# Token pooling, MLP, state-space block, second MLP, final normalisation

A Trainium2 kernel in raw Bass, and a series of changes to it. Each change is traced through the code, then its result is given.

The kernel runs 512 tokens through a pooling layer, an MLP, a grouped state-space block, a second MLP and a final normalisation, with features on partitions and the residual in `h`. Weight units stream in on the sync queue; the scalar engine rounds them into `whi`, the pool engine forms the remainder in `wlo`, and the tensor engine accumulates three products per tile in PSUM banks. The vector engine drains those banks, applies the normalising factors and adds into `h`. Counting semaphores such as `wt_used`, `lo_ready`, `acc_drained` and `h_done` order the five engines. At the end, sums of squares become a per-token factor in `r_tok`, which diagonal matrices and matmuls with `ones` spread over all partitions before `hg` is scaled and stored.

## The inputs

The reference program's inputs, by name, type and shape:

~~~text
x: float32 [1, 512, 1024]
norm_mix_g: float32 [2, 1024]
norm_mlp_g: float32 [2, 1024]
pool_w: float32 [1, 4, 256, 256]
pool_b: float32 [1, 1024]
pool_scale: float32 [1, 1024]
ssm_w_in: float32 [1, 1024, 5152]
ssm_conv_w: float32 [1, 4, 3072]
ssm_conv_b: float32 [1, 3072]
ssm_dt_bias: float32 [1, 32]
ssm_a_log: float32 [1, 32]
ssm_d: float32 [1, 32]
ssm_norm_g: float32 [1, 2048]
ssm_w_out: float32 [1, 2048, 1024]
mlp_w1: float32 [2, 1024, 4096]
mlp_w2: float32 [2, 4096, 1024]
final_g: float32 [1024]
~~~

## The kernel

This version passes the check below. Parts that the changes do not touch are left out, as marked.

~~~python
from contextlib import ExitStack
import concourse.bass as bass
from concourse import mybir
from concourse.alu_op_type import AluOpType as ALU
F32 = mybir.dt.float32
F32R = mybir.dt.float32r
BF16 = mybir.dt.bfloat16
ACT = mybir.ActivationFunctionType
P = 128
TOK = 512
D_MODEL = 1024
KD = D_MODEL // P
D_FF = 4096
WINDOWS = (2, 4, 8, 16)
REACH = 16
HEADS, HD, GROUPS, CHUNKS, CONV_K = 32, 64, 4, 4, 4
HPG = HEADS // GROUPS
GT = HPG * HD // P
D_INNER = HEADS * HD
CONVS = GT + 2
EPS = 1e-5
N_SOFT = 7
U_POOL = 0
U_MLP0 = 2
BLK = 16
U_SSM = U_MLP0 + 64
PER_GROUP = GT + CONVS
SLOTS = 1 + 4 * PER_GROUP + 16
U_OUT = U_SSM + 1 + 4 * PER_GROUP
U_MLP1 = U_OUT + 16
UNITS = U_MLP1 + 64
A_MLP0 = 2
A_SSM = A_MLP0 + 48
A_OUT = A_SSM + 1 + 4 * PER_GROUP
A_MLP1 = A_OUT + 24
COLS = {}
_at = 0
for _name, _n in (("g0", 8), ("g1", 8), ("g2", 8), ("g3", 8), ("gf", 8), ("pool_b", 8),
                  ("pool_scale", 8), ("conv_w", 96), ("conv_b", 24), ("norm_g", 16), ("skip", 16),
                  ("dt_bias", 32), ("a_log", 32)):
    COLS[_name] = _at
    _at += _n
N_PARAMS = _at
CHUNK_AFTER = {3: 0, 5: 1, 7: 2, 9: 3}
FALL_IN = {1: 0, 2: 1, 4: 2, 6: 3}
TIMES_CB_IN = {4: 1, 6: 2, 8: 3}
T_TOKEN, T_LATE_TOKEN = 1, 2
T_STAT, T_SPREAD = 3, 6
T_STAT_END, T_SPREAD_END = 12, 14
T_OUT = GT + 8
def slot_of(g, t):
    return 7 + PER_GROUP * g + t
def conv_slot(n):
    g, q = divmod(n, CONVS)
    return 1 + q if g == 0 else slot_of(g - 1, GT + q)
def slots(g):
    return PER_GROUP if g < GROUPS - 1 else GT + 16
def half_acc(t):
    return slot_of(GROUPS - 1, T_OUT) + 2 * (t - T_OUT)
def build(nc, xt, x_tok, pooling, weights, params, consts, out_t):
    ctx = ExitStack()
    with ctx:
        sem = lambda name: ctx.enter_context(nc.semaphore(name))
# ... lines 64 to 125 left out
        cd, _ = sb("chunk_decay", [P, CHUNKS * HEADS])
        diag = sq[:, GT - 1, :]
        acs_f, _ = sb("a_cs_feature", [HEADS, TOK], F32, o_sq)
        eacs_f, _ = sb("exp_a_cs_feature", [HEADS, TOK], F32, o_sq + TOK * 4)
        assert at[0] <= nc.sbuf_usable_end, (at[0], nc.sbuf_usable_end)
        acs_dram = nc.dram_tensor("acs_scratch", [GROUPS, CHUNKS, HPG, P], F32).ap()
        eacs_dram = nc.dram_tensor("eacs_scratch", [GROUPS, CHUNKS, HPG, P], F32).ap()
        bank = [ctx.enter_context(nc.psum_tensor(f"bank{i}", [P, TOK], F32)) for i in range(8)]
        acc = bank[0:2]
        acc3 = bank[0:3]
        b_misc, b_yd, b_yo, b_st, b_stat = bank[3], bank[4], bank[5], bank[6], bank[7]
        XT_BANK = (b_yd, b_yo, b_st, b_misc)
        x_landed = [sem(f"x_landed{m}") for m in range(KD)]
        xtok_landed = [sem(f"x_token_landed{c}") for c in range(CHUNKS)]
        pools_landed = sem("pooling_matrices_landed")
        sum_ready = sem("x_sums_ready")
        tok_mean = sem("x_mean_ready")
        tok_root = sem("x_root_ready")
        xn_ready = sem("x_token_normed")
        zeros_ready = sem("zeros_ready")
        mix_ready = sem("mix_ready")
        bias_ready = sem("pool_bias_ready")
        biased = sem("x_biased")
        biased_pool = sem("x_biased_pool")
        params_landed = sem("params_landed")
# ... lines 151 to 206 left out
        y_add = sem("y_diag_added")
        y_dec = sem("y_off_decayed")
        y_done = sem("y_off_added")
        h_step = sem("state_step")
        state_ready = sem("state_updated")
        gated = sem("gated")
        ysq_ready = sem("y_squares_ready")
        ysum = sem("y_squares_added")
        yn_ready = sem("y_normed")
        yhi_ready = sem("y_hi_ready")
        ylo_ready = sem("y_lo_ready")
        hg_ready = sem("scaled_ready")
        out_ready = sem("out_ready")
        out_written = sem("out_written")
        def col(name, i, n=1):
            return prm[:, bass.ds(COLS[name] + i, n)]
        prep_from = [None, None, (h_done, 8), (acc_drained, A_OUT + 16), (h_done, 24)]
        gains = ["g0", "g1", "g2", "g3", "gf"]
        sq_base = [None, 0, 8, 16, 24]
        add_base = [None, 1, 10, 19, 28]
        stat_of = [None, 0, 1, 6, 7]
        SSM_ADD, SSM_STAT = 18, 2
        def lo_source(c, half, r=0):
            return lo_ready, 2 * c + half + 1 + 2 * r
        def conv_out(n):
            g, q = divmod(n, CONVS)
            return bf[:, :] if q == 0 else cf[:, g % 2, :] if q == 1 else xact[:, q - 2, :]
        block = ctx.enter_context(nc.Block())
        @block.sync
        def _(sp):
            def load_weights(c, r=0):
                if c >= 2:
                    sp.wait_ge(*lo_source(c - 2, 1, r))
                sp.dma_start(raw[:, c % 2, :], weights[bass.ds(c + r, 1), :, :].rearrange("a p n -> (a p) n")
                             ).then_inc(raw_landed[c % 2], 16)
            def load_acs(g, c):
                if g or c > 1:
                    sp.wait_ge(yd_ready, 4 * g + c - 1)
                sp.dma_start(mbuf[:, c % 2, :],
                             acs_dram[g:g + 1, c, :, :].rearrange("g h t -> g (h t)")
                             .to_broadcast([P, HPG * P])).then_inc(m_landed[c % 2], 16)
            def load_exp_acs(g, c):
                if g or c == 3:
                    sp.wait_ge(y_dec, 3 * g + {1: 0, 2: -1, 3: 1}[c])
                heads = eacs_dram[g:g + 1, c, :, :].rearrange("g (i two) t -> g two i t", two=2)
                for half in range(2):
                    sp.dma_start(e2[64 * half:64 * half + 64, c % 2, :, :],
                                 heads[:, half, :, :].to_broadcast([64, GT, P])).then_inc(e_landed[c % 2], 16)
            for c in range(CHUNKS):
                sp.dma_start(xn[:, c, :], x_tok[c, :, :]).then_inc(xtok_landed[c], 16)
            load_weights(0)
            for m in range(KD):
                if m == 2:
                    load_weights(1)
                sp.dma_start(h[:, m, :], xt[m, :, :]).then_inc(x_landed[m], 16)
            sp.dma_start(cst[:, :], consts).then_inc(consts_landed, 16)
            with sp.Fori(0, (U_SSM + 2) // 2) as i:
                load_weights(2, 2 * i)
                load_weights(3, 2 * i)
            def load_ahead(u):
                if u + 4 < SLOTS + 2:
                    load_weights(U_SSM + u + 4)
            for u in range(5):
                load_ahead(u)
            load_ahead(5)
            sp.wait_ge(acsf_ready, 1)
            sp.wait_ge(decays, 3)
            for g in range(GROUPS):
                for src, dst in ((acs_f, acs_dram), (eacs_f, eacs_dram)):
# ... lines 276 to 278 left out
            load_ahead(6)
            sp.wait_ge(scratch, 2 * GROUPS * 16)
            load_acs(0, 0)
            load_acs(0, 1)
# ... lines 283 to 291 left out
                    elif c in (2, 3) and g + 1 < GROUPS:
                        load_acs(g + 1, c - 2)
                    c = chunk_after.get(t - 1)
                    if c == 1:
                        load_exp_acs(g, 3)
                    elif c == 2 and g + 1 < GROUPS:
                        load_exp_acs(g + 1, 2)
                    if t == 0 and g:
                        load_exp_acs(g, 1)
            with sp.Fori(0, (UNITS - U_MLP1 - 2) // 2) as i:
                load_weights(U_MLP1 + 2, 2 * i)
                load_weights(U_MLP1 + 3, 2 * i)
            for m in range(KD):
                sp.wait_ge(out_ready, m + 1)
                sp.dma_start(out_t[m, :, :], hg[:, m, :]).then_inc(out_written, 16)
            sp.wait_ge(out_written, 16 * KD)
        @block.scalar
        def _(act):
            act.dma_start(pools[:, :, :], pooling).then_inc(pools_landed, 16)
            act.dma_start(prm[:, :], params).then_inc(params_landed, 16)
            def round_half(c, half, r=0):
                if isinstance(r, int) and c + r >= UNITS:
                    return
                if half == 0:
                    act.wait_ge(raw_landed[c % 2], 16 * (c // 2 + 1) + 8 * r)
                if c >= 2:
                    act.wait_ge(wt_used, 2 * (c - 2) + half + 1 + 2 * r)
                part = slice(512 * half, 512 * half + 512)
                act.activation(whi[:, c % 2, part], raw[:, c % 2, part], ACT.Copy).then_inc(hi_ready, 1)
            def round_weights(c, r=0):
                round_half(c, 0, r)
                round_half(c, 1, r)
            def square(m, slot):
                act.activation(sq[:, slot, :], h[:, bass.ds(m, 1), :].rearrange("p a t -> p (a t)"),
                               ACT.Square).then_inc(sq_ready, 1)
            def prepare(n, m, slot, last=False):
                if slot is not None:
                    act.wait_ge(ssq_added, add_base[n] + m - 1)
                s, count = prep_from[n] if n > 1 else (acc_drained, 0) if m < 2 else (pool_added, -2)
                act.wait_ge(s, count + m + 1)
                if last and isinstance(m, int) and m == KD - 1:
                    square(m, slot)
                if last:
                    act.activation(hg[:, bass.ds(m, 1), :], h[:, bass.ds(m, 1), :], ACT.Copy,
                                   scale=col(gains[n], m)).then_inc(hg_ready, 1)
                else:
                    act.activation(xhi[:, bass.ds(m, 1), :], h[:, bass.ds(m, 1), :], ACT.Copy,
                                   scale=col(gains[n], m)).then_inc(xhi_ready, 1)
                if slot is not None and not (last and isinstance(m, int) and m == KD - 1):
                    square(m, slot)
            def root(k, buf=r_tok):
                act.wait_ge(stat_drained, k + 1)
                act.activation(buf[:, :], buf[:, :], ACT.Sqrt).then_inc(sqrt_done, 1)
            act.wait_ge(ssq_added, 1)
# ... lines 346 to 353 left out
            def pooled(m):
                act.wait_ge(mix_ready, m + 1)
                act.activation(xhi[:, m, :], bank[m][:, :], ACT.Copy, scale=col("g0", m)
                               ).then_inc(pooled_hi, 1)
            def add_bias(m):
                act.wait_ge(x_landed[m], 16)
                act.activation(h[:, m, :], h[:, m, :], ACT.Identity, bias=bias[:, m:m + 1]).then_inc(biased, 1)
# ... lines 361 to 379 left out
            round_weights(3)
            def mlp(u0, blk_base, n, n_next):
                for blk in range(2):
                    hid = blk_base + 16 * blk
                    with act.Fori(0, BLK // 2) as i:
                        for e in range(2):
                            round_weights(u0 + 32 * blk + e + 2, 2 * i)
                            if blk == 0 and e == 0:
                                act.wait_ge(ssq_added, add_base[n] + i)
                                square(i, 0)
                            act.wait_ge(hid_sq_ready, hid + e + 1 + 2 * i)
                            act.activation(act_hi[:, bass.ds(2 * i + e, 1), :], tmp[:, e:e + 1, :],
                                           ACT.Copy).then_inc(hid_hi_ready, 1)
                    def down(i, r):
                        for e in range(4):
                            round_weights(u0 + 32 * blk + BLK + e + 2, r)
                            if blk == 1 and e % 2:
                                prepare(n_next, 2 * i + e // 2, e // 2, n_next == 4)
                    with act.Fori(0, 3) as i:
                        down(i, 4 * i)
                    down(3, 12)
            mlp(U_MLP0, 0, 1, 2)
            def ahead(u, half):
                round_half(U_SSM + u + 2, half)
            def first_tap(n):
                act.wait_ge(scaled, n + 1)
                act.activation(conv_out(n), acc3[conv_slot(n) % 3][:, :], ACT.Identity,
                               scale=col("conv_w", 24 * (CONV_K - 1) + n), bias=col("conv_b", n)
                               ).then_inc(tap_ready, 1)
            for u in range(7):
# ... lines 410 to 413 left out
                if u == 0:
                    root(1, rstd)
                    act.activation(exp_a[:, :], col("a_log", 0, HEADS), ACT.Exp).then_inc(dt_exp, 1)
                if u == 1:
                    act.wait_ge(dt_na, 1)
                    act.activation(ex[:, :, :], neg_abs[:, :, :], ACT.Exp).then_inc(dt_exp, 1)
                if u == 5:
                    act.wait_ge(dend_in, 1)
                    act.activation(dend[:, :], dend[:, :], ACT.Exp).then_inc(decays, 1)
                    act.activation(cd[:, :], cum[:, 1, :], ACT.Exp).then_inc(decays, 1)
                    act.wait_ge(acsf_ready, 1)
                    act.activation(eacs_f[:, :], acs_f[:, :], ACT.Exp).then_inc(decays, 1)
            def silu_b_c(g):
                for q in range(2):
                    act.wait_ge(acc_drained, A_SSM + conv_slot(CONVS * g + q) + 1)
                    act.activation(conv_out(CONVS * g + q), conv_out(CONVS * g + q), ACT.Silu).then_inc(bc_act, 1)
            def silu_x(g):
                act.wait_ge(acc_drained, A_SSM + conv_slot(CONVS * g + CONVS - 1) + 1)
                act.activation(xact[:, :, :], xact[:, :, :], ACT.Silu).then_inc(x_act, 1)
            def skip(g):
                act.wait_ge(x_act, g + 1)
                for i in range(GT):
                    act.activation(yx[:, GT * g + i, :], xact[:, i, :], ACT.Copy,
                                   scale=col("skip", GT * g + i)).then_inc(skip_ready, 1)
            def silu_z(g):
                act.wait_ge(acc_drained, A_SSM + slot_of(g, GT - 1) + 1)
                z = zs[:, GT * g:GT * g + GT, :]
                act.activation(z, z, ACT.Silu).then_inc(z_act, 1)
            def b_token(g):
                act.wait_ge(bt_mm, g + 1)
                act.activation(bt[:, :, :], b_misc[:, :].rearrange("p (c n) -> p c n", c=CHUNKS),
                               ACT.Copy).then_inc(bt_ready, 1)
            def exp_segments(g, c):
                act.wait_ge(m_landed[c % 2], 16 * (c // 2 + 1) + 32 * g)
                for h in range(HPG):
                    part = mbuf[:, c % 2, P * h:P * h + P]
                    at_head = HEADS * c + HPG * g + h
                    last = act.activation(part, part, ACT.Relu, scale=-1.0, bias=acs[:, at_head:at_head + 1])
                last.then_inc(fall_ready, 1)
                act.wait_ge(fall_ready, 4 * g + c + 1)
                act.activation(mbuf[:, c % 2, :], mbuf[:, c % 2, :], ACT.Exp, scale=-1.0).then_inc(exp_done, 1)
            def group_squares(g):
                for i in range(GT):
                    act.wait_ge(gated, GT * g + i + 1)
                    act.activation(sq[:, i, :], yx[:, GT * g + i, :], ACT.Square).then_inc(ysq_ready, 1)
            def norm_hi(g):
                for i in range(GT):
                    act.wait_ge(yn_ready, GT * g + i + 1)
                    act.activation(act_hi[:, GT * g + i, :], yx[:, GT * g + i, :], ACT.Copy,
                                   scale=col("norm_g", GT * g + i)).then_inc(yhi_ready, 1)
            for g in range(GROUPS):
                ends = g == GROUPS - 1
                for t in range(slots(g)):
                    u = slot_of(g, t)
                    ahead(u, 0)
                    if t == 0:
                        silu_b_c(g)
                        silu_x(g)
                        if g:
                            silu_z(g - 1)
                    if t == 2:
                        b_token(g)
                    if t == T_STAT + 1 and g:
                        root(SSM_STAT + g - 1)
                    if ends and t == T_STAT_END + 1:
                        root(SSM_STAT + g)
                    ahead(u, 1)
                    if not ends and t >= GT:
                        first_tap(CONVS * (g + 1) + t - GT)
                    if t == 0:
                        skip(g)
                    if t == 1 and g:
                        group_squares(g - 1)
                    if t in FALL_IN:
                        exp_segments(g, FALL_IN[t])
                    if t == T_SPREAD + 1 and g:
                        norm_hi(g - 1)
                    if ends and t == 8:
                        silu_z(g)
                    if ends and t == 10:
                        group_squares(g)
                    if ends and t == T_SPREAD_END:
                        norm_hi(g)
                    if ends and t >= T_OUT + 4:
                        prepare(3, 2 * (t - T_OUT - 4), None)
                        prepare(3, 2 * (t - T_OUT - 4) + 1, None)
# ... lines 500 to 502 left out
        def _(pool):
            def split_half(c, half, r=0):
                if isinstance(r, int) and c + r >= UNITS:
                    return
                pool.wait_ge(hi_ready, 2 * c + half + 1 + 2 * r)
                part = slice(512 * half, 512 * half + 512)
                pool.tensor_tensor(wlo[:, c % 2, part], raw[:, c % 2, part], whi_f[:, c % 2, part],
                                   ALU.subtract).then_inc(lo_ready, 1)
            def split_weights(c, r=0):
                split_half(c, 0, r)
                split_half(c, 1, r)
            def clear_sum(n):
                if n > 1:
                    pool.wait_ge(stat_ready, stat_of[n])
                pool.memset(ssq[:, :], 0.0).then_inc(ssq_added, 1)
            def add_squares(n, m, slot):
                pool.wait_ge(sq_ready, sq_base[n] + m + 1)
                pool.wait_ge(ssq_added, add_base[n] + m)
                pool.tensor_tensor(ssq[:, :], ssq[:, :], sq[:, slot, :], ALU.add).then_inc(ssq_added, 1)
            clear_sum(1)
            split_weights(0)
# ... lines 524 to 530 left out
            split_weights(3)
            def mlp(u0, n, n_next):
                for blk in range(2):
                    with pool.Fori(0, BLK // 2) as i:
                        split_weights(u0 + 32 * blk + 2, 2 * i)
                        if blk == 0:
                            add_squares(n, i, 0)
                        split_weights(u0 + 32 * blk + 3, 2 * i)
                    if blk == 1:
                        clear_sum(n_next)
                    def down(i, r):
                        for e in range(4):
                            split_weights(u0 + 32 * blk + BLK + e + 2, r)
                            if n_next == 4 and isinstance(i, int) and e == 3:
                                continue
                            if blk == 1 and e % 2:
                                add_squares(n_next, 2 * i + e // 2, e // 2)
                    with pool.Fori(0, 3) as i:
                        down(i, 4 * i)
                    down(3, 12)
# ... lines 551 to 556 left out
                    dec[:, c % 2, :].rearrange("p (h d) -> p h d", h=HPG),
                    xdt[:, c, :].rearrange("p (h d) -> p h d", h=HPG),
                    dend[:, HEADS * c + HPG * g:HEADS * c + HPG * g + HPG].unsqueeze(2).to_broadcast([P, HPG, HD]),
                    ALU.mult).then_inc(dec_ready, 1)
            def group_sum(g):
                pool.wait_ge(stat_ready, SSM_STAT + g)
                for i in range(1, GT):
                    pool.wait_ge(ysq_ready, GT * g + i + 1)
                    if i > 1:
                        pool.wait_ge(ysum, (GT - 1) * g + i - 1)
                    pool.tensor_tensor(ssq[:, :], sq[:, 0, :] if i == 1 else ssq[:, :], sq[:, i, :],
                                       ALU.add).then_inc(ysum, 1)
            for u in range(7):
                split_weights(U_SSM + u + 2)
            pool.wait_ge(decays, 1)
            for g in range(GROUPS):
                for t in range(slots(g)):
                    u = slot_of(g, t)
                    split_half(U_SSM + u + 2, 0)
                    if t == 2 and g:
                        group_sum(g - 1)
                    split_half(U_SSM + u + 2, 1)
                    if t == 2:
                        decayed(g, 0)
                        decayed(g, 1)
# ... lines 582 to 588 left out
        def _(pe):
            def three(out, wh, wl, xh, xl, start, stop):
                pe.matmul(out, wh, xh, start=start, stop=False)
                pe.matmul(out, wh, xl, start=False, stop=False)
                return pe.matmul(out, wl, xh, start=False, stop=stop)
            def unit(c, r, out, hi, lo, tile0, start=True, stop=True, tile_wait=None):
                for k in range(8):
                    if k % 4 == 0:
                        pe.wait_ge(*lo_source(c, k // 4, r))
                    if tile_wait is not None:
                        tile_wait(k)
                    w = slice(P * k, P * k + P)
                    last = three(out, whi[:, c % 2, w], wlo[:, c % 2, w], hi[:, tile0 + k, :],
                                 lo[:, tile0 + k, :], start and k == 0, stop and k == 7)
                    if k % 4 == 3:
                        last.then_inc(wt_used, 1)
            def statistic(tiles):
                pe.wait_ge(ssq_added, tiles)
                pe.matmul(b_stat[:, :], ones, ssq[:, :], start=True, stop=True).then_inc(stat_ready, 1)
            def statistic_by_token():
                for c in range(CHUNKS):
                    last = pe.matmul(b_stat[:, c:c + 1], ssq[:, P * c:P * c + P], ones[:, 0:1],
                                     start=True, stop=True)
                last.then_inc(stat_ready, 1)
            def spread(n):
                pe.wait_ge(diag_ready, CHUNKS * (n + 1))
                pe.matmul(b_stat[:, :], ones, diag[:, :], start=True, stop=True).then_inc(spread_ready, 1)
            pe.wait_ge(zeros_ready, 1)
            for m in range(2 * KD):
# ... lines 618 to 629 left out
            def pool_maps(gi):
                pe.wait_ge(lo_ready, gi + 1)
                pe.wait_ge(pooled_lo, 2 * gi + 2)
                for mt in range(2):
                    for k in range(2):
                        w = bass.ds(512 * (gi % 2) + 256 * mt + 128 * k, P)
                        last = three(bank[2 * gi + mt][:, :], whi[:, gi // 2, w], wlo[:, gi // 2, w],
                                     xhi[:, 2 * gi + k, :], xlo[:, 2 * gi + k, :], k == 0, k == 1)
                last.then_inc(wt_used, 1)
            for gi in range(4):
                pool_maps(gi)
            def mlp(u0, a0, x_base, hid_base, squares):
                def accumulator(a, r):
                    pe.wait_ge(acc_drained, a - 1 + r)
                    return acc[(a - a0) % 2][:, :]
                for blk in range(2):
                    with pe.Fori(0, BLK // 2) as i:
                        for e in range(2):
                            out = accumulator(a0 + 24 * blk + e, 2 * i)
                            unit(u0 + 32 * blk + e, 2 * i, out, xhi, xlo, 0,
                                 tile_wait=(lambda k: pe.wait_ge(xlo_ready, x_base + k + 1)) if e == 0 else None)
                    if blk == 0:
                        statistic(squares)
                    base = hid_base + BLK * blk
                    with pe.Fori(0, KD // 2) as i:
                        for e in range(2):
                            out = accumulator(a0 + 24 * blk + BLK + e, 2 * i)
                            for half in range(2):
                                unit(u0 + 32 * blk + BLK + 2 * e + half, 4 * i, out, act_hi, act_lo, 8 * half,
                                     start=half == 0, stop=half == 1,
                                     tile_wait=(lambda k, f=half: pe.wait_ge(hid_lo_ready, base + 8 * f + k + 1))
                                     if e == 0 else None)
            pe.wait_ge(consts_landed, 16)
            mlp(U_MLP0, A_MLP0, 0, 0, 9)
            def ssm_acc(a):
                pe.wait_ge(acc_drained, A_SSM + a - (1 if a < 2 else 2))
                return acc3[a % 3][:, :]
# ... lines 667 to 696 left out
            def token_x(g, c):
                for i in range(GT):
                    last = pe.transpose(XT_BANK[c][:, P * i:P * i + P], xact[:, i, P * c:P * c + P], ident)
                last.then_inc(x_mm, 1)
# ... lines 701 to 726 left out
            def c_chunk(g, c):
                return cf[:, g % 2, P * c:P * c + P]
            def chunk(g, c):
# ... lines 730 to 746 left out
                if c < CHUNKS - 1:
                    pe.wait_ge(dec_ready, 3 * g + c + 1)
                    pe.wait_ge(bt_ready, g + 1)
                    if c == 0:
                        pe.wait_ge(xdt_ready, 4 * g + 3)
                    pe.matmul(b_st[:, :], bt[:, c, :], dec[:, c % 2, :], start=True, stop=True).then_inc(st_ready, 1)
            for g in range(GROUPS):
                ends = g == GROUPS - 1
                for t in range(slots(g)):
# ... lines 756 to 758 left out
                    elif ends and t >= GT:
                        unit(U_SSM + u, 0, ssm_acc(u), act_hi, act_lo, 0,
                             tile_wait=(lambda k: pe.wait_ge(ylo_ready, k + 1)) if t == GT else None)
                    else:
                        unit(U_SSM + u, 0, ssm_acc(u), xhi, xlo, 0)
# ... lines 764 to 771 left out
                        statistic_by_token()
                    if t == T_SPREAD and g:
                        spread(g - 1)
                    if t in CHUNK_AFTER:
                        chunk(g, CHUNK_AFTER[t])
                    if ends and t == T_STAT_END:
                        pe.wait_ge(yn_ready, GT * g)
                        pe.wait_ge(ysum, (GT - 1) * (g + 1))
                        statistic_by_token()
                    if ends and t == T_SPREAD_END:
                        spread(g)
            mlp(U_MLP1, A_MLP1, 16, 32, 27)
            pe.wait_ge(ssq_added, add_base[4] + KD - 1)
            for c in range(CHUNKS):
                pe.matmul(bank[2 + c][:, 0:1], ssq[:, P * c:P * c + P], ones[:, 0:1], start=True, stop=False)
            pe.wait_ge(sq_ready, sq_base[4] + KD)
            for c in range(CHUNKS):
                last = pe.matmul(bank[2 + c][:, 0:1], sq[:, 1, P * c:P * c + P], ones[:, 0:1],
                                 start=False, stop=True)
            last.then_inc(stat_ready, 1)
            for c in range(CHUNKS):
                pe.wait_ge(diag_ready, CHUNKS * GROUPS + c + 1)
                last = pe.matmul(b_stat[:, P * c:P * c + P], ones, diag[:, P * c:P * c + P], start=True, stop=True)
            last.then_inc(spread_ready, 1)
        @block.vector
        def _(dve):
            steps = [0]
            def link(ins):
                steps[0] += 1
                ins.then_inc(chain, 1)
                dve.wait_ge(chain, steps[0])
            def residue(n, m):
                dve.wait_ge(xhi_ready, 8 * (n - 1) + m + 1)
                tile = bass.ds(m, 1)
                dve.scalar_tensor_tensor(out=xlo[:, tile, :], in0=h[:, tile, :], scalar=col(gains[n], m),
                                         in1=xhi_f[:, tile, :], op0=ALU.mult, op1=ALU.subtract
                                         ).then_inc(xlo_ready, 1)
            def mean(k, buf, n):
                dve.wait_ge(stat_ready, k + 1)
                dve.tensor_scalar(buf[:, :], b_stat[:, :], 1.0 / n, EPS, ALU.mult, ALU.add
                                  ).then_inc(stat_drained, 1)
            def invert(k, buf, roots):
                if roots is None:
                    dve.wait_ge(stat_drained, k + 1)
                else:
                    dve.wait_ge(sqrt_done, roots)
                dve.reciprocal(buf[:, :], buf[:, :]).then_inc(recip_done, 1)
            def make_diagonals(roots):
                dve.wait_ge(sqrt_done, roots)
                dve.reciprocal(r_tok[:, :], r_tok[:, :]).then_inc(inverted, 1)
                dve.wait_ge(inverted, roots - 1)
                for c in range(CHUNKS):
                    dve.tensor_scalar(diag[:, P * c:P * c + P], ident, r_tok[:, c:c + 1], None, ALU.mult
                                      ).then_inc(diag_ready, 1)
            dve.memset(zeros[:, :], 0.0).then_inc(zeros_ready, 1)
            for c in range(CHUNKS):
                r = r_tok[:, c:c + 1]
                dve.wait_ge(sum_ready, c + 1)
                dve.tensor_scalar(r, r, 1.0 / D_MODEL, EPS, ALU.mult, ALU.add).then_inc(tok_mean, 1)
                dve.wait_ge(tok_root, c + 1)
                link(dve.reciprocal(r, r))
                for half in range(2):
                    part = xn[:, c, 512 * half:512 * half + 512]
                    dve.tensor_scalar(part, part, r, None, ALU.mult).then_inc(xn_ready, 1)
                if c == 0:
                    dve.wait_ge(params_landed, 16)
                    dve.tensor_tensor(bias[:, :], col("pool_b", 0, KD), col("pool_scale", 0, KD), ALU.mult
                                      ).then_inc(bias_ready, 1)
            def pooled_residue(m):
                dve.wait_ge(pooled_hi, m + 1)
                dve.scalar_tensor_tensor(out=xlo[:, m, :], in0=bank[m][:, :], scalar=col("g0", m),
                                         in1=xhi_f[:, m, :], op0=ALU.mult, op1=ALU.subtract
                                         ).then_inc(pooled_lo, 1)
            def add_pooled(m):
                dve.wait_ge(wt_used, m // 2 + 1)
                if m < 5:
                    dve.wait_ge(biased, m + 1)
                else:
                    dve.wait_ge(biased_pool, m - 4)
                dve.scalar_tensor_tensor(out=h[:, m, :], in0=bank[m][:, :], scalar=col("pool_scale", m),
                                         in1=h[:, m, :], op0=ALU.mult, op1=ALU.add
                                         ).then_inc(acc_drained if m < 2 else pool_added, 1)
            for m in range(4):
                pooled_residue(m)
# ... lines 856 to 867 left out
            def mlp(u0, a0, hid_base, k, n_next):
                for blk in range(2):
                    with dve.Fori(0, BLK // 2) as i:
                        for e in range(2):
                            dve.wait_ge(wt_used, 2 * (u0 + 32 * blk + e + 1) + 4 * i)
                            count = hid_base + BLK * blk + e
                            a = a0 + 24 * blk + e
                            dve.tensor_scalar(tmp[:, e, :], acc[(a - a0) % 2][:, :], 0.0, None, ALU.max
                                              ).then_inc(acc_drained, 1)
                            dve.wait_ge(acc_drained, a + 1 + 2 * i)
                            dve.tensor_tensor(tmp[:, e, :], tmp[:, e, :], tmp[:, e, :], ALU.mult
                                              ).then_inc(hid_sq_ready, 1)
                            dve.wait_ge(hid_hi_ready, count + 1 + 2 * i)
                            tile = bass.ds(2 * i + e, 1)
                            dve.tensor_tensor(act_lo[:, tile, :], tmp[:, e:e + 1, :], act_hi_f[:, tile, :],
                                              ALU.subtract).then_inc(hid_lo_ready, 1)
                    if blk == 0:
                        mean(k, rstd, D_MODEL)
                        invert(k, rstd, None)
                        dve.wait_ge(recip_done, 1 if k == 0 else 3)
                    with dve.Fori(0, KD // 2) as i:
                        for e in range(2):
                            dve.wait_ge(wt_used, 2 * (u0 + 32 * blk + BLK + 2 * e + 2) + 8 * i)
                            a = a0 + 24 * blk + BLK + e
                            tile = bass.ds(2 * i + e, 1)
                            dve.tensor_tensor(tmp[:, e, :], acc[(a - a0) % 2][:, :], rstd[:, :], ALU.mult
                                              ).then_inc(acc_drained, 1)
                            dve.wait_ge(acc_drained, a + 1 + 2 * i)
                            dve.tensor_tensor(h[:, tile, :], h[:, tile, :], tmp[:, e:e + 1, :], ALU.add
                                              ).then_inc(h_done, 1)
                            if blk == 1 and n_next is not None:
                                residue(n_next, 2 * i + e)
            mlp(U_MLP0, A_MLP0, 0, 0, 2)
            def unit_done(u):
                dve.wait_ge(wt_used, 2 * (U_SSM + u + 1))
            def conv_scale(n):
                p = acc3[conv_slot(n) % 3][:, :]
                unit_done(conv_slot(n))
                dve.tensor_tensor(p, p, rstd[:, :], ALU.mult).then_inc(scaled, 1)
            def conv_taps(n):
                p, out = acc3[conv_slot(n) % 3], conv_out(n)
                dve.wait_ge(tap_ready, n + 1)
                for k in range(CONV_K - 2, -1, -1):
# ... lines 911 to 913 left out
                    dve.scalar_tensor_tensor(out=out[:, back:], in0=p[:, 0:TOK - back],
                                             scalar=col("conv_w", 24 * k + n), in1=out[:, back:],
                                             op0=ALU.mult, op1=ALU.add
                                             ).then_inc(acc_drained if k == 0 else conv_step, 1)
            unit_done(0)
            mean(1, rstd, D_MODEL)
            invert(1, rstd, 1)
            dve.wait_ge(recip_done, 2)
            dve.tensor_tensor(tmp[:, 0, :], acc3[0][:, :], rstd[:, :], ALU.mult).then_inc(acc_drained, 1)
            dve.wait_ge(consts_landed, 16)
            conv_scale(0)
# ... lines 925 to 929 left out
            dve.scalar_tensor_tensor(out=neg_abs[:, :, :], in0=dtx[:, :, :], scalar=-1.0, in1=dtx[:, :, :],
                                     op0=ALU.mult, op1=ALU.min).then_inc(dt_na, 1)
            link(dve.tensor_scalar(mx[:, :, :], dtx[:, :, :], 0.0, None, ALU.max))
            conv_scale(1)
            conv_taps(1)
            dve.wait_ge(dt_exp, 2)
            link(dve.tensor_scalar(rc[:, :, :], ex[:, :, :], 2.0, None, ALU.add))
            link(dve.reciprocal(rc[:, :, :], rc[:, :, :]))
# ... lines 938 to 959 left out
            def by_head(ap):
                return ap.rearrange("p (h d) -> p h d", h=HPG)
            def of_group(t, c, g, n):
                return t[:, HEADS * c + HPG * g:HEADS * c + HPG * g + HPG].unsqueeze(2).to_broadcast([P, HPG, n])
            def y_chunk(g, c):
                return yx[:, GT * g:GT * g + GT, P * c:P * c + P]
            def tiles(ap):
                return ap.rearrange("p (i t) -> p i t", i=GT)
            def masked_cb(g):
                dve.wait_ge(cb_mm, g + 1)
                dve.tensor_tensor(cbm[:, :, :], b_stat[:, :].rearrange("p (c t) -> p c t", c=CHUNKS),
                                  upper.unsqueeze(1).to_broadcast([P, CHUNKS, P]), ALU.mult).then_inc(cbm_ready, 1)
# ... lines 972 to 1015 left out
            def token_mean(g):
                dve.wait_ge(stat_ready, SSM_STAT + g + 1)
                dve.tensor_scalar(r_tok[:, :], b_stat[:, 0:CHUNKS], GROUPS / D_INNER, EPS, ALU.mult, ALU.add
                                  ).then_inc(stat_drained, 1)
            def norm_y(g):
                dve.wait_ge(spread_ready, g + 1)
                for i in range(GT):
                    y = yx[:, GT * g + i, :]
                    dve.tensor_tensor(y, y, b_stat[:, :], ALU.mult).then_inc(yn_ready, 1)
            def norm_lo(g, i):
                dve.wait_ge(yhi_ready, GT * g + i + 1)
                dve.scalar_tensor_tensor(out=act_lo[:, GT * g + i, :], in0=yx[:, GT * g + i, :],
                                         scalar=col("norm_g", GT * g + i), in1=act_hi_f[:, GT * g + i, :],
                                         op0=ALU.mult, op1=ALU.subtract).then_inc(ylo_ready, 1)
            def gate_in(g, t):
                u = slot_of(g, t)
                unit_done(u)
                dve.tensor_tensor(zs[:, GT * g + t, :], acc3[u % 3][:, :], rstd[:, :], ALU.mult
                                  ).then_inc(acc_drained, 1)
            def add_output(m, a):
                dve.tensor_tensor(h[:, m, :], h[:, m, :], acc3[a % 3][:, :], ALU.add).then_inc(acc_drained, 1)
            def add_half_outputs(t):
                for half in range(2):
                    dve.wait_ge(wt_used, 2 * (U_SSM + slot_of(GROUPS - 1, t)) + half + 1)
                    m = 2 * ((t - T_OUT) % 4) + half
                    if t >= T_OUT + 4:
                        dve.wait_ge(acc_drained, A_OUT + 8 + m + 1)
                    else:
                        dve.wait_ge(acc_drained, A_OUT + m + 1)
                    add_output(m, half_acc(t) + half)
                    if t >= T_OUT + 4:
                        residue(3, m)
# ... lines 1048 to 1087 left out
                        add_output(t - GT, u)
                    else:
                        conv_scale(CONVS * (g + 1) + t - GT)
                        conv_taps(CONVS * (g + 1) + t - GT)
                    if t == 2:
                        decay_times_cb(g, 0)
                    if t == T_STAT + 1 and g:
                        make_diagonals(SSM_STAT + g - 1)
                    if t in (8, 9) and g:
                        norm_lo(g - 1, 2 * (t - 8))
                        norm_lo(g - 1, 2 * (t - 8) + 1)
            mlp(U_MLP1, A_MLP1, 32, 6, None)
            dve.wait_ge(stat_ready, 8)
            for c in range(CHUNKS):
                last = dve.tensor_scalar(r_tok[:, c:c + 1], bank[2 + c][:, 0:1], 1.0 / D_MODEL, EPS,
                                         ALU.mult, ALU.add)
            last.then_inc(stat_drained, 1)
            make_diagonals(6)
            dve.wait_ge(spread_ready, GROUPS + 1)
            for m in range(KD):
                dve.wait_ge(hg_ready, m + 1)
                dve.tensor_tensor(hg[:, m, :], hg[:, m, :], b_stat[:, :], ALU.mult).then_inc(out_ready, 1)
def kernel(**inputs):
    import numpy as np
    import concourse.bacc as bacc
    from concourse.bass_utils import run_bass_kernel_spmd
    a = {k: np.asarray(v) for k, v in inputs.items()}
    def units(w, k_tiles=8):
        k, n = w.shape
        t = w.reshape(k // (P * k_tiles), k_tiles, P, n // P, P)
        return t.transpose(3, 0, 2, 1, 4).reshape(-1, P, k_tiles * P)
    def mlp(i):
        w1, w2 = a["mlp_w1"][i], a["mlp_w2"][i]
        parts = []
        for blk in range(2):
            cols = slice(blk * BLK * P, (blk + 1) * BLK * P)
            parts += [units(w1[:, cols]), units(w2[cols, :])]
        return parts
# ... lines 1126 to 1130 left out
    def conv_cols(g):
        return np.r_[b0 - x0 + g * P:b0 - x0 + (g + 1) * P, c0 - x0 + g * P:c0 - x0 + (g + 1) * P,
                     g * gw:(g + 1) * gw]
# ... lines 1134 to 1145 left out
    def tiles(v):
        return v.reshape(-1, P).T
# ... lines 1148 to 1174 left out
    args = [nc.dram_tensor(k, list(v.shape), F32, kind="ExternalInput").ap() for k, v in arrays.items()]
    out_t = nc.dram_tensor("out_t", [KD, P, TOK], F32, kind="ExternalOutput").ap()
# ... lines 1177 to 1180 left out
~~~

## The check

Each version is built for the chip and then run in the instruction-level simulator with its race detector on. The run must end, and the outputs must be finite and agree with the reference within bounds. A version can fail by a data race (a PSUM bank conflict among them), a semaphore race, a deadlock, NaN or inf, wrong values, a read of memory that it has not written, or a refusal by the build. The simulator fills memory that was never written with NaN and refuses most reads of bytes that still belong to an earlier tile.

## Change 1, to the kernel above

~~~diff
--- before.py
+++ after.py
@@ -48,6 +48,8 @@
 T_STAT, T_SPREAD = 3, 6
 T_STAT_END, T_SPREAD_END = 12, 14
 T_OUT = GT + 8
+HALF = TOK // 2
+OUT_PARTS = ((0, 0, 4), (0, 4, 8), (1, 0, 4), (1, 4, 6), (1, 6, 8))
 def slot_of(g, t):
     return 7 + PER_GROUP * g + t
 def conv_slot(n):
@@ -135,6 +137,7 @@
         acc3 = bank[0:3]
         b_misc, b_yd, b_yo, b_st, b_stat = bank[3], bank[4], bank[5], bank[6], bank[7]
         XT_BANK = (b_yd, b_yo, b_st, b_misc)
+        spread_half = (b_stat, b_st)
         x_landed = [sem(f"x_landed{m}") for m in range(KD)]
         xtok_landed = [sem(f"x_token_landed{c}") for c in range(CHUNKS)]
         pools_landed = sem("pooling_matrices_landed")
@@ -216,6 +219,9 @@
         yhi_ready = sem("y_hi_ready")
         ylo_ready = sem("y_lo_ready")
         hg_ready = sem("scaled_ready")
+        last_scaled = sem("last_tile_scaled")
+        last_added = sem("last_tile_added")
+        last_sq = sem("last_tile_squared")
         out_ready = sem("out_ready")
         out_written = sem("out_written")
         def col(name, i, n=1):
@@ -301,10 +307,12 @@
             with sp.Fori(0, (UNITS - U_MLP1 - 2) // 2) as i:
                 load_weights(U_MLP1 + 2, 2 * i)
                 load_weights(U_MLP1 + 3, 2 * i)
-            for m in range(KD):
-                sp.wait_ge(out_ready, m + 1)
-                sp.dma_start(out_t[m, :, :], hg[:, m, :]).then_inc(out_written, 16)
-            sp.wait_ge(out_written, 16 * KD)
+            for i, (half, m0, m1) in enumerate(OUT_PARTS):
+                part = slice(HALF * half, HALF * half + HALF)
+                sp.wait_ge(out_ready, i + 1)
+                sp.dma_start(out_t[m0:m1, :, part].rearrange("m p t -> p m t"), hg[:, m0:m1, part]
+                             ).then_inc(out_written, 16)
+            sp.wait_ge(out_written, 16 * len(OUT_PARTS))
         @block.scalar
         def _(act):
             act.dma_start(pools[:, :, :], pooling).then_inc(pools_landed, 16)
@@ -328,9 +336,13 @@
                 if slot is not None:
                     act.wait_ge(ssq_added, add_base[n] + m - 1)
                 s, count = prep_from[n] if n > 1 else (acc_drained, 0) if m < 2 else (pool_added, -2)
-                act.wait_ge(s, count + m + 1)
                 if last and isinstance(m, int) and m == KD - 1:
-                    square(m, slot)
+                    for half in range(2):
+                        part = slice(HALF * half, HALF * half + HALF)
+                        act.wait_ge(last_added, half + 1)
+                        act.activation(sq[:, slot, part], h[:, m, part], ACT.Square).then_inc(last_sq, 1)
+                else:
+                    act.wait_ge(s, count + m + 1)
                 if last:
                     act.activation(hg[:, bass.ds(m, 1), :], h[:, bass.ds(m, 1), :], ACT.Copy,
                                    scale=col(gains[n], m)).then_inc(hg_ready, 1)
@@ -781,18 +793,23 @@
                     if ends and t == T_SPREAD_END:
                         spread(g)
             mlp(U_MLP1, A_MLP1, 16, 32, 27)
+            def keep_clock(n):
+                for _ in range(n):
+                    pe.matmul(acc[0][:, 0:P], ones, ident, start=True, stop=True)
             pe.wait_ge(ssq_added, add_base[4] + KD - 1)
             for c in range(CHUNKS):
                 pe.matmul(bank[2 + c][:, 0:1], ssq[:, P * c:P * c + P], ones[:, 0:1], start=True, stop=False)
-            pe.wait_ge(sq_ready, sq_base[4] + KD)
+            keep_clock(3)
             for c in range(CHUNKS):
+                pe.wait_ge(last_sq, c // 2 + 1)
                 last = pe.matmul(bank[2 + c][:, 0:1], sq[:, 1, P * c:P * c + P], ones[:, 0:1],
                                  start=False, stop=True)
             last.then_inc(stat_ready, 1)
+            keep_clock(5)
             for c in range(CHUNKS):
                 pe.wait_ge(diag_ready, CHUNKS * GROUPS + c + 1)
-                last = pe.matmul(b_stat[:, P * c:P * c + P], ones, diag[:, P * c:P * c + P], start=True, stop=True)
-            last.then_inc(spread_ready, 1)
+                pe.matmul(spread_half[c // 2][:, P * (c % 2):P * (c % 2) + P], ones, diag[:, P * c:P * c + P],
+                          start=True, stop=True).then_inc(spread_ready, 1)
         @block.vector
         def _(dve):
             steps = [0]
@@ -885,7 +902,7 @@
                         mean(k, rstd, D_MODEL)
                         invert(k, rstd, None)
                         dve.wait_ge(recip_done, 1 if k == 0 else 3)
-                    with dve.Fori(0, KD // 2) as i:
+                    with dve.Fori(0, KD // 2 - (n_next is None and blk)) as i:
                         for e in range(2):
                             dve.wait_ge(wt_used, 2 * (u0 + 32 * blk + BLK + 2 * e + 2) + 8 * i)
                             a = a0 + 24 * blk + BLK + e
@@ -1097,16 +1114,32 @@
                         norm_lo(g - 1, 2 * (t - 8))
                         norm_lo(g - 1, 2 * (t - 8) + 1)
             mlp(U_MLP1, A_MLP1, 32, 6, None)
+            m = KD - 2
+            dve.wait_ge(wt_used, 2 * (UNITS - 2))
+            dve.tensor_tensor(tmp[:, 0, :], acc[0][:, :], rstd[:, :], ALU.mult).then_inc(acc_drained, 1)
+            dve.wait_ge(acc_drained, A_MLP1 + 47)
+            dve.tensor_tensor(h[:, m, :], h[:, m, :], tmp[:, 0, :], ALU.add).then_inc(h_done, 1)
+            m = KD - 1
+            halves = [slice(HALF * half, HALF * half + HALF) for half in range(2)]
+            dve.wait_ge(wt_used, 2 * UNITS)
+            for part in halves:
+                dve.tensor_tensor(tmp[:, 1, part], acc[1][:, part], rstd[:, part], ALU.mult).then_inc(last_scaled, 1)
+            for half, part in enumerate(halves):
+                dve.wait_ge(last_scaled, half + 1)
+                dve.tensor_tensor(h[:, m, part], h[:, m, part], tmp[:, 1, part], ALU.add).then_inc(last_added, 1)
             dve.wait_ge(stat_ready, 8)
             for c in range(CHUNKS):
                 last = dve.tensor_scalar(r_tok[:, c:c + 1], bank[2 + c][:, 0:1], 1.0 / D_MODEL, EPS,
                                          ALU.mult, ALU.add)
             last.then_inc(stat_drained, 1)
             make_diagonals(6)
-            dve.wait_ge(spread_ready, GROUPS + 1)
-            for m in range(KD):
-                dve.wait_ge(hg_ready, m + 1)
-                dve.tensor_tensor(hg[:, m, :], hg[:, m, :], b_stat[:, :], ALU.mult).then_inc(out_ready, 1)
+            dve.wait_ge(hg_ready, KD)
+            for half, m0, m1 in OUT_PARTS:
+                part = slice(HALF * half, HALF * half + HALF)
+                dve.wait_ge(spread_ready, GROUPS + 2 * half + 2)
+                dve.tensor_tensor(hg[:, m0:m1, part], hg[:, m0:m1, part],
+                                  spread_half[half][:, 0:HALF].unsqueeze(1).to_broadcast([P, m1 - m0, HALF]), ALU.mult
+                                  ).then_inc(out_ready, 1)
 def kernel(**inputs):
     import numpy as np
     import concourse.bacc as bacc
~~~

The change handles the last tile and the output in token halves, puts the final spread's halves in `b_stat` and `b_st`, and adds filler matmuls on `acc[0]`. Two things are to be checked: whether every vector-engine read of `acc[0]` is ordered before `keep_clock` writes it, and whether each `spread_ready` threshold implies that the half read from `spread_half` is complete and its bank no longer written.

The vector engine's last down loop makes `KD // 2 - 1`, three, trips, so the second MLP gives `acc_drained` 16 + 8 + 16 + 6 increments. The separate read of `acc[0]` for tile 6 is the 47th, and its add into `h` waits for `A_MLP1 + 47` before raising `h_done` to 31. The scalar engine squares tile 6 after that count, and the pool engine's add then brings `ssq_added` to 35, for which the tensor engine waits before `keep_clock`. Later vector reads use `acc[1]`, banks 2 to 5 and `spread_half`, so no read of `acc[0]` remains.

Four earlier `spread` calls leave `spread_ready` at 4. Matmuls 0 and 1 write `b_stat` and raise it to 5 and 6; matmuls 2 and 3 write `b_st` and raise it to 7 and 8. The TensorE page of the Trainium skill states that matmuls complete in program order. Threshold 6 thus means columns 0 to 255 of `b_stat` are finished and only `b_st` is still written; threshold 8 means the same columns of `b_st` are finished.

Verdict: it passes the check.

Result: the version passed the check.

## Change 2, on top of change 1

~~~diff
--- before.py
+++ after.py
@@ -795,10 +795,11 @@
             mlp(U_MLP1, A_MLP1, 16, 32, 27)
             def keep_clock(n):
                 for _ in range(n):
-                    pe.matmul(acc[0][:, 0:P], ones, ident, start=True, stop=True)
+                    pe.matmul(bank[6][:, 0:P], ones, ident, start=True, stop=True)
             pe.wait_ge(ssq_added, add_base[4] + KD - 1)
             for c in range(CHUNKS):
                 pe.matmul(bank[2 + c][:, 0:1], ssq[:, P * c:P * c + P], ones[:, 0:1], start=True, stop=False)
+            pe.wait_ge(acc_drained, A_MLP1 + 47)
             keep_clock(3)
             for c in range(CHUNKS):
                 pe.wait_ge(last_sq, c // 2 + 1)
~~~

The change moves the `keep_clock` matmuls from `acc[0]` to `bank[6]` and makes the tensor engine wait on `acc_drained` before the first of them. Two things are to be checked: whether no `keep_clock` write to `bank[6]` can disturb the spread half that `b_st` holds, and whether `acc_drained` reaches `A_MLP1 + 47` without depending on later tensor-engine work.

`bank[6]` is `b_st`, and `keep_clock` writes its columns 0 to 127. Both calls, of three and five matmuls, stand before the spread loop in the tensor engine's program, and matmuls complete in that order. Spread matmuls 2 and 3 then write columns 0 to 127 and 128 to 255 with `start=True`, overwriting the filler; the second clears status bits in the bank but leaves the first one's data. No filler follows, and the multiply for `half` 1 reads after `spread_ready` reaches 8, the last spread. The fillers between the opening and closing sums in banks 2 to 5 touch another bank.

The second MLP raises `acc_drained` by 16 + 8 + 16 + 6, and the vector read of `acc[0]` for tile 6 adds the 47th. That read waits for `wt_used` at `2 * (UNITS - 2)`, 370, which the tensor engine reaches with unit 184, inside `mlp(U_MLP1, A_MLP1, 16, 32, 27)`. That tensor-engine work precedes the new wait in program order, and the vector engine has not yet waited for `stat_ready` 8. No circle forms.

Verdict: it passes the check.

Result: the version passed the check.

## Change 3, on top of change 1

~~~diff
--- before.py
+++ after.py
@@ -799,6 +799,7 @@
             pe.wait_ge(ssq_added, add_base[4] + KD - 1)
             for c in range(CHUNKS):
                 pe.matmul(bank[2 + c][:, 0:1], ssq[:, P * c:P * c + P], ones[:, 0:1], start=True, stop=False)
+            pe.wait_ge(acc_drained, A_MLP1 + 47)
             keep_clock(3)
             for c in range(CHUNKS):
                 pe.wait_ge(last_sq, c // 2 + 1)
@@ -902,7 +903,7 @@
                         mean(k, rstd, D_MODEL)
                         invert(k, rstd, None)
                         dve.wait_ge(recip_done, 1 if k == 0 else 3)
-                    with dve.Fori(0, KD // 2 - (n_next is None and blk)) as i:
+                    with dve.Fori(0, KD // 2) as i:
                         for e in range(2):
                             dve.wait_ge(wt_used, 2 * (u0 + 32 * blk + BLK + 2 * e + 2) + 8 * i)
                             a = a0 + 24 * blk + BLK + e
~~~

The change adds an `acc_drained` wait before `keep_clock(3)` and lets the vector engine's last down-projection loop run all `KD // 2` iterations ahead of the separate code for the last two tiles. Two things are to be checked: whether each tile of `h` receives its down-projection exactly once, and whether `acc_drained` at `A_MLP1 + 47` implies that no read of `acc[0]` remains when `keep_clock` writes it.

With `KD // 2` trips the last loop covers tiles 0 to 7: its fourth trip scales `acc[0]` and `acc[1]` and adds them into tiles 6 and 7. The code after `mlp(U_MLP1, A_MLP1, 32, 6, None)` then scales both banks again and adds them a second time. Tiles 6 and 7 receive their down-projection twice, which is a fault in the values.

The loops now raise `acc_drained` by 16 + 8 + 16 + 8, so `A_MLP1 + 47` is reached by the fourth trip's read of `acc[0]`. The same trip raises `h_done` to 31, which lets tile 6 be squared and `ssq_added` reach 35. Both tensor-engine waits before `keep_clock(3)` can thus be satisfied before the vector engine's tail begins. The tail's own read of `acc[0]` waits only for `wt_used` at 370, a count from matmuls older than the filler. Nothing orders this read against the filler's write to `acc[0]`, bank 0, so the two engines can be in that bank together. This comes before the repeated adds, since the read is the tail's first operation.

Verdict: it fails with a data race.

Result: the version failed with a data race.

~~~text
PsumBankConflict: PSUM bank conflict (core 0): DVE READ(bank0) and the earlier PE WRITE(bank0) both use PSUM bank 0, partitions 0-31, and nothing orders them: the earlier instruction is PE instruction #4860 and engine DVE is only synchronized with PE instructions through #4853. Two engines may not access one 2048-byte PSUM bank within the same 32-partition quadrant at the same time, reads included and whether or not their bytes overlap (here partitions 0-127 on PE and 0-127 on DVE): the bank is one single-ported RAM per partition and the hardware does not arbitrate. On trn2 the NEFF runs to completion and NRT reports TRAINIUM_NC_ERROR_TYPE_PSUM_COLLISION (NRT_EXEC_COMPLETED_WITH_ERR, code 1004), a colliding read can return corrupted data and a colliding Activation or DVE write is mostly dropped; measured for every pairing of a PE write, an Activation read or write and a DVE read or write in one block, clean across quadrants and across banks. Order the two with a semaphore wait, or put them on different banks. (neuron-cc's scheduler fences such pairs, in a pass concourse does not run; Tile serializes the accesses to each PSUM bank.)
[cut]
~~~
